# A change to a kernel

A Trainium2 kernel in Tile. Each change is traced through the code before it is run; then its result is given, and at the end why.

## The inputs

From the reference program:

~~~python
D_MODEL = 1024
BATCH = 1
SEQ = 512
DEPTH = 2
D_FF = 2816
NORM_EPS = 1e-6
FFN_RES_WEIGHT = 0.5
D_CONV = D_MODEL
CONV_WIDTH = 31
CONV_LN_EPS = 1e-5
MLA_HEADS = 8
Q_LORA = 512
KV_LORA = 256
QK_NOPE = 128
QK_ROPE = 64
V_HEAD = 128
ROPE_THETA = 10000.0
Q_BLOCK = 128
IN_COLS = 2 * D_CONV + Q_LORA + KV_LORA + QK_ROPE
OUT_COLS = D_CONV + MLA_HEADS * V_HEAD
RWKV_HEAD = 64
RWKV_HEADS = D_MODEL // RWKV_HEAD
DECAY_LORA = 64
AAA_LORA = 64
GATE_LORA = 128
RWKV_GN_EPS = 64e-5
N_SHIFT_MIX = 6
kernel_name = 'hybrid_conv_mla_rwkv7_macaron'
~~~

The reference program's inputs, by name, type and shape:

~~~text
x: float32 [1, 512, 1024]
positions: int32 [1, 512]
ffn_norm: float32 [2, 2, 1024]
ffn_w_gate: float32 [2, 2, 1024, 2816]
ffn_w_up: float32 [2, 2, 1024, 2816]
ffn_w_down: float32 [2, 2, 2816, 1024]
mix_norm_even: float32 [1, 1024]
w_in: float32 [1, 1024, 2880]
conv_w: float32 [1, 31, 1024]
conv_b: float32 [1, 1024]
conv_ln_g: float32 [1, 1024]
conv_ln_b: float32 [1, 1024]
q_norm: float32 [1, 512]
w_uq: float32 [1, 512, 1536]
kv_norm: float32 [1, 256]
w_ukv: float32 [1, 256, 2048]
w_out: float32 [1, 2048, 1024]
mix_norm_odd: float32 [1, 1024]
time_mu: float32 [1, 6, 1024]
w_r: float32 [1, 1024, 1024]
w_k: float32 [1, 1024, 1024]
w_v: float32 [1, 1024, 1024]
w_o: float32 [1, 1024, 1024]
w0: float32 [1, 1024]
w1: float32 [1, 1024, 64]
w2: float32 [1, 64, 1024]
a0: float32 [1, 1024]
a1: float32 [1, 1024, 64]
a2: float32 [1, 64, 1024]
g1: float32 [1, 1024, 128]
g2: float32 [1, 128, 1024]
k_k: float32 [1, 1024]
k_a: float32 [1, 1024]
r_k: float32 [1, 16, 64]
ln_x_g: float32 [1, 1024]
ln_x_b: float32 [1, 1024]
final_norm: float32 [1024]
~~~

## The kernel

This version passes the check below. Parts that the changes do not touch are left out, as marked.

~~~python
from contextlib import ExitStack, contextmanager
from itertools import zip_longest
import numpy as np
import concourse.bass as bass
import concourse.tile as tile
from concourse import mybir
from concourse.masks import make_identity
F32 = mybir.dt.float32
F32R = mybir.dt.float32r
I32 = mybir.dt.int32
AF = mybir.ActivationFunctionType
ALU = mybir.AluOpType
AX = mybir.AxisListType
P = 128
T = 512
D = 1024
KD = D // P
DFF = 2816
NJ = DFF // P
NORM_EPS = 1e-6
C = 64
NC = T // C
RAW, UNIT = 8, 4
PE_CONV = 4
CONV_STEPS = 1, 2, 5, 5, 5, 6, 6, 6, 6, 7
FIRST = 2
MIX_GROUPS = 1, 1, 1, 1, 1, 3
RWKV_GROUPS = 4, 4
PROJ_GROUPS = {"w_k": (2, 2, 2, 2), "w_r": (2, 2, 2, 2), "w_v": (2, 2, 2, 2)}
DECAY = float(np.exp(-0.5))
ROWS = slice(0, 64), slice(64, P)
class Weights:
    def __init__(self, k, src, nblocks, name):
        self.k, self.src, self.n, self.name = k, src, nblocks, name
        self.q = self.loaded = 0
        self.raws, self.raw, self.hi, self.lo = [], None, None, None
    def load(self):
        k, q = self.k, self.loaded
        u, c, m = q // 16, q % 16, min(RAW, self.n - q)
        raw = k.wpool.tile([P, RAW * P], F32, tag="raw", name=f"{self.name}r{q}", bufs=k.nraw)
        k.nc.sync.dma_start(out=raw[:, : m * P], in_=self.src[u, :, c * P : (c + m) * P])
        self.raws.append(raw)
        self.loaded += m
    def next(self, n=1):
        k, nc, q = self.k, self.k.nc, self.q
        if q % RAW == 0:
            if self.loaded == q:
                self.load()
            self.raw = self.raws.pop(0)
        if q % UNIT == 0:
            m = min(UNIT, self.n - q)
            part = self.raw[:, (q % RAW) * P : (q % RAW + m) * P]
            self.hi = k.wpool.tile([P, UNIT * P], F32R, tag="whi", name=f"{self.name}h{q}", bufs=k.nsplit)
            self.lo = k.wpool.tile([P, UNIT * P], F32R, tag="wlo", name=f"{self.name}l{q}", bufs=k.nsplit)
            nc.scalar.copy(out=self.hi[:, : m * P], in_=part)
            nc.vector.tensor_sub(self.lo[:, : m * P], part, self.hi[:, : m * P].bitcast(F32))
        self.q += n
        s = slice((q % UNIT) * P, (q % UNIT + n) * P)
        return self.hi[:, s], self.lo[:, s]
class Trunk:
    def __init__(self, tc, ctx, vecs):
        self.tc, self.nc = tc, tc.nc
        nc = self.nc
        self.cpool = ctx.enter_context(tc.tile_pool(name="consts", bufs=1))
        self.dram = ctx.enter_context(tc.tile_pool(name="scratch", bufs=1, space=bass.MemoryType.DRAM))
        self.vecs, self.vec = vecs, {}
        self.load_vectors(self.cpool, "norms")
        self.ident = self.cpool.tile([P, P], F32, name="ident")
        make_identity(nc, self.ident)
        self.ones = self.cpool.tile([P, P], F32, name="ones")
        nc.gpsimd.memset(self.ones, 1.0)
        self.mhalf = self.cpool.tile([P, 8], F32, name="mhalf")
        nc.scalar.activation(out=self.mhalf, in_=self.ones[:, 0:8], func=AF.Copy, scale=-0.5)
        self.rest_mu = self.cpool.tile([P, 6 * KD], F32, name="rest_mu")
        nc.vector.tensor_scalar(out=self.rest_mu, in0=self.col("time_mu", 0, 6 * KD), scalar1=-1.0, scalar2=1.0, op0=ALU.mult, op1=ALU.add)
        self.x = [self.cpool.tile([P, T], F32, name=f"x{f}") for f in range(KD)]
        self.n = 0
        self.nraw, self.nsplit = 3, 4
        self.wpool = ctx.enter_context(tc.tile_pool(name="weights", bufs=1))
        self.xpool = ctx.enter_context(tc.tile_pool(name="operands", bufs=1))
    @contextmanager
    def phase(self, name, bufs, banks):
        self.bufs = bufs
        with self.tc.tile_pool(name=name, bufs=1, reuse_waits="tile") as self.apool:
            with self.psum_banks(name, banks):
                yield
    @contextmanager
    def psum_banks(self, name, banks):
        self.banks = banks
        with self.tc.tile_pool(name=name + "_ps", bufs=1, space=bass.MemoryType.PSUM, reuse_waits="tile") as self.ps:
            yield
    def tile(self, name, tag="t", dt=F32, n=T):
        self.n += 1
        if tag == "xs":
            return self.xpool.tile([P, n], dt, tag=tag, name=f"{name}_{self.n}", bufs=16)
        return self.apool.tile([P, n], dt, tag=tag, name=f"{name}_{self.n}", bufs=self.bufs[tag])
    def small(self, name, n=4, dt=F32):
        self.n += 1
        return self.apool.tile([P, n], dt, tag=f"s{n}", name=f"{name}_{self.n}", bufs=self.bufs.get(f"s{n}", 8))
    def psum(self, name, tag="ps"):
        self.n += 1
        return self.ps.tile([P, T], F32, tag=tag, name=f"{name}_{self.n}", bufs=self.banks[tag])
    def col(self, name, k=0, n=1):
        part, c, _ = COLS[name]
        return self.vec[part][:, c + k : c + k + n]
    def load_vectors(self, pool, part):
        cols = PARTS[part]
        t = pool.tile([P, cols.stop - cols.start], F32, tag="vec", name="vec_" + part, bufs=1)
        self.nc.sync.dma_start(out=t, in_=self.vecs[:, cols])
        self.vec[part] = t
    def product(self, out, w, x, start, stop):
        nc = self.nc
        (wh, wl), (xh, xl) = w, x
        nc.tensor.matmul(out, lhsT=wh, rhs=xh, start=start, stop=False)
        nc.tensor.matmul(out, lhsT=wh, rhs=xl, start=False, stop=False)
        nc.tensor.matmul(out, lhsT=wl, rhs=xh, start=False, stop=stop)
    def split(self, src, name, tag):
        hi, lo = self.tile(name + "h", tag, F32R), self.tile(name + "l", tag, F32R)
        self.nc.scalar.copy(out=hi, in_=src)
        self.nc.vector.tensor_sub(lo, src, hi.bitcast(F32))
        return hi, lo
    def sum_squares(self, tiles, tag="t"):
        nc = self.nc
        sqs = []
        for x in tiles:
            sq = self.tile("sq", tag)
            nc.scalar.activation(out=sq, in_=x, func=AF.Square)
            if len(sqs) == 2:
                nc.vector.tensor_add(sqs[0], sqs[0], sqs.pop())
            sqs.append(sq)
        return sqs
    def token_mean(self, addends, count, tag="pt", eps=0.0):
        nc = self.nc
        ps = self.psum("tf", tag)
        for i, a in enumerate(addends):
            for b in range(4):
                nc.tensor.matmul(ps[:, b : b + 1], lhsT=a[:, b * P : (b + 1) * P], rhs=self.ones[:, 0:1],
                                 start=i + b == 0, stop=(i == len(addends) - 1), skip_group_check=True)
        m = self.small("tm")
        nc.vector.tensor_scalar(out=m, in0=ps[:, 0:4], scalar1=1.0 / count, scalar2=eps, op0=ALU.mult, op1=ALU.add)
        return m
    def inv_root(self, m, r=None):
        r = self.small("ir") if r is None else r
        self.nc.gpsimd.tensor_tensor(out=r, in0=m, in1=self.mhalf[:, 0:4], op=ALU.pow)
        return r
    def spread_psum(self, r, tag="t", bank="pt"):
        nc = self.nc
        dg = self.tile("dg", tag)
        for b in range(4):
            nc.vector.tensor_scalar_mul(dg[:, b * P : (b + 1) * P], self.ident, r[:, b : b + 1])
        ps = self.psum("bc", bank)
        nc.tensor.matmul(ps, lhsT=self.ones, rhs=dg, start=True, stop=True)
        return ps
    def await_norm(self, gain, last=False):
        self.n += 1
        self.gain, self.last, self.xs = gain, last, []
        self.squares = [self.cpool.tile([P, T], F32, tag="r", name=f"r{self.n}", bufs=2)]
    def finished(self, f):
        nc = self.nc
        g = self.col(self.gain, f)
        sq = self.tile("sq") if f else self.squares[0]
        if self.last:
            self.xs.append(self.tile("xg", "xs"))
        else:
            self.xs.append((self.tile("xh", "xs", F32R), self.tile("xl", "xs", F32R)))
# ... lines 166 to 175 left out
    def norm_column(self):
        rcol = self.cpool.tile([P, 4], F32, tag="rcol", name=f"rcol{self.n}", bufs=2)
        return self.inv_root(self.token_mean(self.squares, D, eps=NORM_EPS), rcol)
    def norm(self):
        rcol = self.norm_column()
        self.nc.vector.tensor_copy(self.squares[0], self.spread_psum(rcol))
        return self.squares[0], rcol
    def ffn(self, name, w_gu, w_down, coming, x=None, out=None):
        with self.phase(name, {"h": 2 * NJ, "t": 10}, {"ps": 6, "pt": 2}):
            gu = Weights(self, w_gu, 2 * NJ * KD, name + "gu")
            if x is not None:
                for f in range(KD):
                    self.nc.sync.dma_start(out=self.x[f], in_=x[:, f, :])
                    if f in (0, 2, 4):
                        gu.load()
                    self.finished(f)
            self.ffn_body(name, gu, w_down, coming, out)
    def dense_group(self, n, w, xs, tag="ps"):
        out = [self.psum("grp", tag) for _ in range(n)]
        for k, x in enumerate(xs):
            for ps in out:
                self.product(ps, w.next(), x, k == 0, k == len(xs) - 1)
        return out
    def ffn_body(self, name, gu, w_down, coming, out):
        nc = self.nc
        xs = self.xs
        dn = Weights(self, w_down, NJ * KD, name + "dn")
        first = self.dense_group(2 * FIRST, gu, xs)
        r, _ = self.norm()
        hs = []
        for j in range(NJ):
# ... lines 207 to 212 left out
            t = self.tile("t")
            nc.vector.tensor_mul(t, ps[0], r)
            s = self.tile("s")
            nc.scalar.activation(out=s, in_=t, func=AF.Silu)
            h = self.tile("h")
            nc.vector.tensor_mul(h, s, ps[1])
            hs.append(self.split(h, "h", "h"))
        self.await_norm(*coming)
        for f in range(KD):
            p = self.psum("d")
            self.dense(p, dn, hs)
            t = self.tile("t")
            nc.vector.scalar_tensor_tensor(out=t, in0=p, scalar=0.5, in1=r, op0=ALU.mult, op1=ALU.mult)
            nc.vector.tensor_add(self.x[f], self.x[f], t)
            self.finished(f)
            if self.last and f == 5:
                half = self.turned(0)
        if self.last:
            self.final(out, half)
    def rope_tables(self, pos):
        nc = self.nc
        pi = self.tile("pos", dt=I32)
        nc.sync.dma_start(out=pi, in_=pos.partition_broadcast(P))
        a, n, c = self.tile("ang"), self.tile("turn"), self.tile("red")
        self.cos, self.sin = self.tile("cos", "a"), self.tile("sin", "a")
        nc.vector.tensor_copy(a, pi)
        nc.vector.tensor_scalar_mul(a, a, self.col("inv_freq"))
        magic = 1.5 * 2.0**23
        nc.vector.tensor_scalar(out=n, in0=a, scalar1=1 / (2 * np.pi), scalar2=magic, op0=ALU.mult, op1=ALU.add)
        nc.vector.tensor_scalar_add(n, n, -magic)
        c1 = 6.28125
        c2 = float(np.float32(np.floor((2 * np.pi - c1) * 2**20) / 2**20))
        for part in (c1, c2, 2 * np.pi - c1 - c2):
            nc.vector.scalar_tensor_tensor(out=a, in0=n, scalar=-part, in1=a, op0=ALU.mult, op1=ALU.add)
        nc.vector.tensor_scalar(out=a, in0=a, scalar1=3.1415925, scalar2=-3.1415925, op0=ALU.min, op1=ALU.max)
        nc.vector.scalar_tensor_tensor(out=c, in0=a, scalar=-1.0, in1=a, op0=ALU.mult, op1=ALU.max)
        nc.scalar.activation(out=self.sin, in_=a, func=AF.Sin, scale=self.col("sign"))
        nc.scalar.activation(out=self.cos, in_=c, func=AF.Sin, scale=-1.0, bias=self.col("half_pi"))
    def rope(self, src, out):
        nc = self.nc
        sw, t = self.tile("sw"), self.tile("rt")
        nc.scalar.copy(out=sw[0:64, :], in_=src[64:128, :])
        nc.scalar.copy(out=sw[64:128, :], in_=src[0:64, :])
        nc.vector.tensor_mul(t, src, self.cos)
        nc.vector.tensor_mul(sw, sw, self.sin)
        nc.vector.tensor_add(out, t, sw)
    def latent(self, zs, gain, r, rcol):
        nc = self.nc
        m = self.token_mean(self.sum_squares(zs, "ln"), len(zs) * P, "pt")
        v, f = self.small("lv"), self.small("lf")
        nc.vector.tensor_mul(v, m, rcol)
        nc.vector.tensor_mul(v, v, rcol)
        nc.vector.tensor_scalar_add(v, v, NORM_EPS)
        nc.vector.tensor_mul(f, self.inv_root(v), rcol)
        rho = self.tile("rho", "ln")
        nc.vector.tensor_copy(rho, self.spread_psum(f, "ln", "pt"))
        out = []
        for k, z in enumerate(zs):
            nc.vector.scalar_tensor_tensor(out=z, in0=z, scalar=self.col(gain, k), in1=rho, op0=ALU.mult, op1=ALU.mult)
            out.append(self.split(z, "lat", "a"))
        return out
    def dense(self, out, w, xs):
        for i, x in enumerate(xs):
            self.product(out, w.next(), x, i == 0, i == len(xs) - 1)
    def mixer(self, pos, *args):
        with self.phase("mixer", {"a": 34, "cv": KD - PE_CONV, "ct": PE_CONV, "p": 10, "t": 5, "ln": 3, "s1": 12, f"s{3 * PE_CONV}": 1}, {"ps": 3, "sc": 2, "pt": 2, "wo": 1}):
            self.load_vectors(self.apool, "mixer")
            self.rope_tables(pos)
            self.conv_pad()
            self.causal_mask()
            self.mixer_body(*args)
    def causal_mask(self):
        nc = self.nc
        self.mask = self.apool.tile([P, T], F32, tag="mask", name="mask", bufs=1)
        nc.gpsimd.memset(self.mask, 0.0)
        nc.gpsimd.affine_select(out=self.mask[:, T - P :], in_=self.mask[:, T - P :], pattern=[[-1, P]],
                                compare_op=ALU.is_ge, fill=-1e30, base=0, channel_multiplier=1)
    def conv_pad(self):
        self.hd = self.dram.tile([PE_CONV, P, T + 3], F32, name="hd")
        z = self.small("pad", 3 * PE_CONV)
        self.nc.gpsimd.memset(z, 0.0)
        self.nc.sync.dma_start(out=self.hd[:, :, 0:3].rearrange("c p t -> p c t"), in_=z.rearrange("p (c t) -> p c t", t=3))
    def tap_weights(self, c):
        ws = []
        for g in range(2):
            d = self.tile("cd", "a").rearrange("p (m i) -> p m i", i=32)
            self.nc.vector.tensor_mul(d, self.col("conv_t", 32 * c + 16 * g, 16).unsqueeze(2).to_broadcast([P, 16, 32]),
                                      self.col("diag", 0, 32).unsqueeze(1).to_broadcast([P, 16, 32]))
            ws += [d[:, m] for m in range(16)]
        return ws
    def conv_taps(self, c, ws):
        nc = self.nc
        xs = []
        for g in range(4):
            src = self.hd[c, 32 * g : 32 * g + 32]
            xs.append(self.tile("cx", "xs"))
            self.nc.sync.dma_start(out=xs[g], in_=bass.AP(src.tensor, src.offset, [[1, 4], [T + 3, 32], [1, T]]))
        ps = self.psum("cv", "pt")
        for m in range(8):
            for g in range(4):
                nc.tensor.matmul(ps[32 * g : 32 * g + 32, 4 * m :], lhsT=ws[8 * g + m], rhs=xs[g][:, : T - 4 * m],
                                 start=m == 0, stop=m == 7, skip_group_check=True)
        out = self.tile("cv", "ct")
        nc.scalar.activation(out=out, in_=ps, func=AF.Identity, bias=self.col("conv_b", c))
        return out
    def mixer_body(self, w_in, w_uq, w_uk, w_uv, w_out_attn, w_out_conv, coming):
        nc = self.nc
        scale = (128 + 64) ** -0.5
        xs = self.xs
        w = Weights(self, w_in, 23 * KD, "win")
        z = []
        first = self.dense_group(3, w, xs)
        r, rcol = self.norm()
        for i in range(6):
            if i < 3:
                ps = first[i]
            else:
                ps = self.psum("lat")
                self.dense(ps, w, xs)
            z.append(self.tile("z", "a"))
            nc.scalar.copy(out=z[i], in_=ps)
        ps = self.psum("kpe")
        self.dense(ps, w, xs)
        kr = self.tile("kr")
        nc.vector.tensor_mul(kr, ps, r)
        self.rope(kr, kr)
        kpe = []
        for par in range(2):
            kpe.append(self.tile("kpe", "a"))
            nc.vector.tensor_scalar_mul(kpe[par], kr, self.col("parity", par))
        hc = []
        taps = [self.tap_weights(0)]
        for c in range(KD):
            if c == 0:
                xq = self.latent(z[:4], "q_norm", r, rcol)
                xkv = self.latent(z[4:], "kv_norm", r, rcol)
            pa, pg = self.psum("ca"), self.psum("cg", "sc")
            self.dense(pa, w, xs)
            self.dense(pg, w, xs)
            t = self.tile("gl")
            nc.vector.tensor_mul(t, pg, r)
            nc.scalar.activation(out=t, in_=t, func=AF.Tanh, scale=0.5)
            nc.vector.scalar_tensor_tensor(out=t, in0=t, scalar=1.0, in1=r, op0=ALU.add, op1=ALU.mult)
            h = self.tile("hc", "a") if c >= PE_CONV else t
            nc.vector.scalar_tensor_tensor(out=h, in0=pa, scalar=0.5, in1=t, op0=ALU.mult, op1=ALU.mult)
            hc.append(h)
            if c < PE_CONV:
                self.nc.sync.dma_start(out=self.hd[c, :, 3:], in_=h)
        wv = Weights(self, w_uv, 16, "wuv")
        v = [[None] * 2 for _ in range(4)]
        for g in range(2):
            wb = [wv.next(4) for _ in range(2)]
            for b in range(4):
                ps = self.psum("v")
                for k in range(2):
                    xh, xl = (a[:, b * P : (b + 1) * P] for a in xkv[k])
                    wh, wl = wb[k]
# ... lines 370 to 372 left out
                v[b][g] = self.tile("v", "a")
                nc.scalar.copy(out=v[b][g], in_=ps)
        wq, wk = Weights(self, w_uq, 12 * 4, "wuq"), Weights(self, w_uk, 16, "wuk")
        def scores(h):
            nonlocal qpe
            if h % 2 == 0:
                ps = self.psum("qpe")
                self.dense(ps, wq, xq)
                qpe = self.tile("qpe", "p")
                self.rope(ps, qpe)
            psq, psk = self.psum("qn"), self.psum("kn")
            self.dense(psq, wq, xq)
            self.dense(psk, wk, xkv)
            qn, kn = self.tile("qn", "p"), self.tile("kn", "p")
            nc.scalar.copy(out=qn, in_=psq)
            nc.scalar.copy(out=kn, in_=psk)
            out = []
            for i in range(4):
                n, q = (i + 1) * P, slice(i * P, (i + 1) * P)
                ps = self.psum("sc", "sc")
                nc.tensor.matmul(ps[:, :n], lhsT=qn[:, q], rhs=kn[:, :n], start=True, stop=False)
                nc.tensor.matmul(ps[:, :n], lhsT=qpe[:, q], rhs=kpe[h % 2][:, :n], start=False, stop=True)
                p = self.tile("p", "p")
                low, den = self.small("low", 1), self.small("den", 1)
                nc.vector.tensor_tensor_reduce(out=p[:, :n], in0=ps[:, :n], in1=self.mask[:, T - n :], scale=-scale,
                                               scalar=3e38, op0=ALU.add, op1=ALU.min, accum_out=low)
                nc.scalar.activation(out=p[:, :n], in_=p[:, :n], func=AF.Exp, scale=-1.0, bias=low, accum_out=den)
                nc.vector.reciprocal(den, den)
                nc.scalar.activation(out=p[:, :n], in_=p[:, :n], func=AF.Copy, scale=den)
                out.append(p)
            return out
        def values(h, probs):
            po = self.psum("o")
            for i, p in enumerate(probs):
                n, q = (i + 1) * P, slice(i * P, (i + 1) * P)
                pt = self.psum("pt", "pt")
                for b in range(i + 1):
                    nc.tensor.transpose(pt[:, b * P : (b + 1) * P], p[:, b * P : (b + 1) * P], self.ident)
                pT = self.tile("pT")
                nc.scalar.copy(out=pT[:, :n], in_=pt[:, :n])
                for b in range(i + 1):
                    nc.tensor.matmul(po[:, q], lhsT=v[b][h // 4][:, (h % 4) * P : (h % 4 + 1) * P],
                                     rhs=pT[:, b * P : (b + 1) * P], start=(b == 0), stop=(b == i))
            return self.split(po, "o", "xs")
        qpe, os = None, []
        probs = scores(0)
        cs = [self.conv_taps(c, taps[c] if c < len(taps) else self.tap_weights(c)) for c in range(PE_CONV)]
        conv = self.conv_out(hc, cs, w_out_conv)
        for h in range(8):
            after = scores(h + 1) if h < 7 else None
            os.append(values(h, probs))
            probs = after
            for _ in range(CONV_STEPS.count(h)):
                next(conv)
        for _ in conv:
            pass
        wo = Weights(self, w_out_attn, KD * KD, "woa")
        self.await_norm(*coming)
        self.close(wo, os, MIX_GROUPS, "ps")
    def close(self, w, xs, groups, tag, old=None):
        f = 0
        for n in groups:
            for ps in self.dense_group(n, w, xs, tag):
                self.nc.vector.tensor_add(self.x[f], (old or self.x)[f], ps)
                self.finished(f)
                f += 1
    def conv_out(self, hc, cs, w_out):
        nc = self.nc
        for c in range(PE_CONV, KD):
            a = self.tile("cv", "cv")
            nc.vector.tensor_scalar(out=a, in0=hc[c], scalar1=self.col("conv_w", 31 * c + 30), scalar2=self.col("conv_b", c),
                                    op0=ALU.mult, op1=ALU.add)
            for s in range(1, 31):
                nc.vector.scalar_tensor_tensor(out=a[:, s:], in0=hc[c][:, : T - s], scalar=self.col("conv_w", 31 * c + 30 - s),
                                               in1=a[:, s:], op0=ALU.mult, op1=ALU.add)
            cs.append(a)
        yield
        mu = self.spread_psum(self.token_mean(cs, D, "wo"), "ln", "wo")
        for a in cs:
            nc.vector.tensor_sub(a, a, mu)
        rs = self.spread_psum(self.inv_root(self.token_mean(self.sum_squares(cs, "ln"), D, "wo", 1e-5)), "ln", "wo")
        ys = []
        for c, a in enumerate(cs):
            nc.vector.scalar_tensor_tensor(out=a, in0=a, scalar=self.col("conv_ln_g", c), in1=rs, op0=ALU.mult, op1=ALU.mult)
            nc.scalar.activation(out=a, in_=a, func=AF.Silu, bias=self.col("conv_ln_b", c))
            ys.append(self.split(a, "cy", "a"))
        yield
        wo = Weights(self, w_out, KD * KD, "woc")
        for f in range(KD):
            ps = self.psum("wo", "wo")
            self.dense(ps, wo, ys)
            nc.vector.tensor_add(self.x[f], self.x[f], ps)
            yield
    def time_mix(self, src, coming):
        bufs = {"t": 13, "s": 6, "mx": 2, "q": 4, "so0": 2, "so1": 2, "m": 3}
        with self.phase("rwkv", bufs, {"ps": 2, "xy": 4, "pt": 2}):
            self.load_vectors(self.apool, "rwkv")
            self.recur(*self.time_mix_inputs(src), coming)
    def keep(self, name, dt=F32, n=T):
        return self.apool.tile([P, n], dt, tag=name, name=name, bufs=1)
    def time_mix_inputs(self, src):
        nc = self.nc
        def derived(name, src, mul, add):
            out = self.keep(name, n=src.shape[1])
            nc.vector.tensor_scalar(out=out, in0=src, scalar1=mul, scalar2=add, op0=ALU.mult, op1=ALU.add)
            return out
        self.half_w0 = derived("half_w0", self.col("w0", 0, KD), 0.5, 0.0)
# ... lines 480 to 483 left out
        self.resets = self.apool.tile([P, T], F32, tag="resets", name="resets", bufs=1)
# ... lines 485 to 489 left out
        self.kbd = self.dram.tile([NC, 2, P, 4, 2, C], F32, name="kbd")
        self.ard = self.dram.tile([NC // 2, 4, P, 2, 2, 2 * C], F32, name="ard")
        self.ebd, self.ud = (self.dram.tile([NC // 2, 2, P, 4, 2 * C], F32, name=n) for n in ("ebd", "ud"))
        self.ld = [self.dram.tile([C, 2, 4, NC, C], F32, name=f"ld{g}") for g in range(2)]
        self.td = [self.dram.tile([P, 32, 32], F32, name=f"td{g}") for g in range(2)]
        self.tnd = [self.dram.tile([64, 32, 32], F32, name=f"tnd{g}") for g in range(2)]
        spill = self.dram.tile([KD, P, T], F32, name="spill")
        for k in range(KD):
            self.nc.sync.dma_start(out=spill[k], in_=self.x[k])
        hid, hg = self.lora_hidden(src["w_lora1"])
        xn = self.x
        w = {n: Weights(self, src[n], m, n) for n, m in
             (("w_r", 64), ("w_k", 64), ("w_v", 64), ("w_o", 64), ("w_g2", 8))}
        high = self.tc.high_priority
# ... lines 504 to 508 left out
        raw, *wa = (self.tile("wa", "q", dt, n=KD * P) for dt in (F32, F32R, F32R))
        self.nc.sync.dma_start(out=raw, in_=src["w_wa"])
        nc.scalar.copy(out=wa[0], in_=raw)
        nc.vector.tensor_sub(wa[1], raw, wa[0].bitcast(F32))
        vectors = []
# ... lines 514 to 521 left out
        for f in range(KD):
            ps = next(r)
            with high():
                self.readout(f, self.receptance(f, ps, self.tile("ro", "s")))
# ... lines 526 to 534 left out
    def gates(self, hg, w):
        nc = self.nc
        self.gate = []
        for f in range(KD):
            ps = self.psum("g2", "xy")
            self.product(ps, w.next(), hg, True, True)
            if f % 2 == 0:
                self.gate.append(self.tile("gate", "q", n=2 * T).rearrange("p (f t) -> p f t", f=2))
            nc.scalar.activation(out=self.gate[f // 2][:, f % 2], in_=ps, func=AF.Copy, scale=self.col("ln_x_g", f))
            nc.vector.scalar_tensor_tensor(out=self.ys[f], in0=self.ys[f], scalar=self.col("ln_x_b", f), in1=ps, op0=ALU.add, op1=ALU.mult)
    def time_mix_output(self, w, spill, coming):
        nc = self.nc
        old = []
        for k in range(KD):
            old.append(self.tile("xo"))
            self.nc.sync.dma_start(out=old[k], in_=spill[k])
        gated = []
        for f in range(KD):
            gated.append(self.split(self.ys[f], "yo", "xs"))
        self.await_norm(*coming)
        self.close(w, gated, RWKV_GROUPS, "xy", old)
    def project(self, xn, m, w, groups):
        xs = []
        for n in groups:
            out = [self.psum("pr", "xy") for _ in range(n)]
            for k in range(KD):
                if len(xs) <= k:
                    xs.append(self.mix_tile(xn, m, k))
                for ps in out:
                    self.product(ps, w.next(), xs[k], k == 0, k == KD - 1)
            yield from out
    def mix_tile(self, xn, i, k):
        c = KD * i + k
        nc = self.nc
        hi, lo = (self.tile(n, "xs", F32R) for n in ("xmh", "xml"))
        t = self.tile("mx", "mx")
        nc.scalar.activation(out=t, in_=xn[k], func=AF.Copy, scale=self.rest_mu[:, c : c + 1])
        nc.vector.scalar_tensor_tensor(out=t[:, 1:], in0=xn[k][:, : T - 1], scalar=self.col("time_mu", c), in1=t[:, 1:],
                                       op0=ALU.mult, op1=ALU.add)
        nc.scalar.copy(out=hi, in_=t)
        nc.vector.tensor_sub(lo, t, hi.bitcast(F32))
        return hi, lo
    def decays(self, f, w, hid):
        nc = self.nc
        pw, pa = self.psum("w", "xy"), self.psum("a", "xy")
        for n, (wp, hp) in enumerate(((0, 0), (0, 1), (1, 0))):
# ... lines 581 to 583 left out
        s, a, gate, nkk = (self.tile(n) for n in ("s", "a", "gate", "nkk"))
# ... lines 585 to 599 left out
        pd, be = self.pb[:, f, :T], self.pb[:, f, T:]
# ... lines 601 to 603 left out
        nc.scalar.copy(out=e.rearrange("p (h v) -> p h v", v=64), in_=n.unsqueeze(2).to_broadcast([P, 8, 64]))
# ... lines 605 to 618 left out
        nc.scalar.copy(out=a, in_=self.chunk_products(be, nkk))
        for j in range(2):
            self.nc.sync.dma_start(out=self.ld[g][:, j, i], in_=a[ROWS[1 - j]].rearrange("p (c t) -> p c t", c=NC))
    def receptance(self, f, pr, ro):
        nc = self.nc
        nc.vector.scalar_tensor_tensor(out=self.ys[f], in0=pr, scalar=self.col("r_k", f), in1=self.ys[f], op0=ALU.mult, op1=ALU.mult)
        nc.vector.tensor_mul(ro, pr, self.pb[:, f, :T])
        return ro
    def readout(self, f, ro):
        nc = self.nc
        self.by_chunk(self.ard[:, f // 2, :, f % 2, 1], ro)
        eb = self.tile("eb", "s")
        nc.vector.tensor_mul(eb.rearrange("p (c t) -> p c t", c=NC), self.chunk_products(self.pb[:, f, T:], ro).rearrange("p (c t) -> p c t", c=NC),
                             self.col("mask", C, C).unsqueeze(1).to_broadcast([P, NC, C]))
        self.by_chunk(self.ebd[:, f // 4, :, f % 4], eb)
    def by_chunk(self, out, t):
        self.nc.sync.dma_start(out=out.rearrange("c p t -> p c t"), in_=t.rearrange("p (c t) -> p c t", c=out.shape[0]))
    def chunk_products(self, a, b):
        ps = self.psum("ab")
        for c in range(NC):
            t = slice(c * C, c * C + C)
            for j in range(2):
                self.nc.tensor.matmul(ps[ROWS[1 - j], t], lhsT=a[ROWS[j], t], rhs=b[ROWS[j], t], start=True, stop=True)
        return ps
    def solve(self, g):
        nc = self.nc
        lt = self.tile("ls", "q", n=1024).rearrange("p (s t) -> p s t", s=32)
        tt = self.tile("ts", "q", n=1024).rearrange("p (s t) -> p s t", s=32)
# ... lines 647 to 651 left out
        for j in range(31):
            shape = [P, j + 1, 31 - j]
            o = self.tile("so", f"so{g}", n=256)[:, : (j + 1) * (31 - j)].rearrange("p (s t) -> p s t", s=j + 1)
# ... lines 655 to 657 left out
        for h in range(4):
            t = slice(8 * h, 8 * h + 8)
            tn = self.tile("tn", f"so{g}", n=256).rearrange("p (t s) -> p t s", s=32)
            nc.scalar.copy(out=tn[0:64], in_=tt[0:64, :, t].rearrange("p s t -> p t s"))
            self.nc.sync.dma_start(out=self.tnd[g][:, t], in_=tn[0:64])
    def merge(self, g):
        nc = self.nc
        us = [self.tile("u", "q", n=2 * T).rearrange("p (x t) -> p x t", t=C) for _ in range(2)]
# ... lines 666 to 671 left out
        lq, tq, uq, zq = (self.tile(n).rearrange("p (x t) -> p x t", t=32) for n in ("lq", "tq", "uq", "zq"))
# ... lines 673 to 677 left out
        ps = self.psum("z")
# ... lines 679 to 682 left out
        nc.scalar.copy(out=zq.rearrange("p x t -> p (x t)"), in_=ps)
# ... lines 684 to 692 left out
    def values(self, f, pv):
# ... lines 694 to 697 left out
        vf = self.tile("vf")
        nc.scalar.copy(out=vf, in_=pv)
        ps = self.psum("vt")
# ... lines 701 to 708 left out
        ps = self.psum("bo", "pt")
        nc.tensor.matmul(ps, lhsT=self.col("same", 0, P), rhs=self.ys[f], start=True, stop=True)
        y = self.ys[f]
        nc.vector.tensor_mul(y, vf, ps)
    def head_sums(self, x):
        ps = self.psum("hs")
        for b in range(4):
            self.nc.tensor.matmul(ps[:, 2 * b : 2 * b + 2], lhsT=x[:, b * P : (b + 1) * P], rhs=self.col("same", 0, P)[:, ::64],
                                  start=True, stop=True)
        return ps[:, 0:8]
    def lora_hidden(self, w_lora):
        nc = self.nc
        raw = [self.wpool.tile([P, RAW * P], F32, tag="raw", name=f"wl1_{h}", bufs=self.nraw) for h in range(2)]
# ... lines 722 to 724 left out
        for k in range(KD):
            w = raw[k // 4][:, (k % 4) * 256 : (k % 4 + 1) * 256]
            for shift in range(2):
                wm = self.wpool.tile([P, UNIT * P], F32R, tag=("whi", "wlo")[shift], name=f"wm{k}{shift}", bufs=self.nsplit)
# ... lines 729 to 743 left out
        t = self.tile("hid")
        hid, gate = ([self.keep(n + p, F32R) for p in "hl"] for n in ("hid", "hg"))
        def combine(t, cur, prev):
            before = self.tile("hp")
            nc.vector.tensor_mul(t, cur, r)
            nc.vector.tensor_mul(before, prev, r)
            nc.vector.tensor_add(t[:, 1:], t[:, 1:], before[:, : T - 1])
        combine(t, *hs[:2])
        nc.scalar.activation(out=t[0:64], in_=t[0:64], func=AF.Tanh)
        nc.scalar.copy(out=hid[0], in_=t)
        nc.vector.tensor_sub(hid[1], t, hid[0].bitcast(F32))
        t = self.tile("hg")
# ... lines 756 to 758 left out
        nc.scalar.copy(out=gate[0], in_=t)
        nc.vector.tensor_sub(gate[1], t, gate[0].bitcast(F32))
        return hid, gate
    def recur(self, hg, w, spill, coming):
# ... lines 763 to 771 left out
        def load(p, b):
            ar = [self.tile("ar", "xs").rearrange("p (i j t) -> p i j t", i=2, j=2) for _ in range(2)]
            eb = self.tile("ebt", "xs").rearrange("p (i t) -> p i t", i=4)
            for t, src in ((ar[0], self.ard[p, 2 * b]), (ar[1], self.ard[p, 2 * b + 1]), (eb, self.ebd[p, b])):
                self.nc.sync.dma_start(out=t, in_=src)
            loaded[b] = ar, eb
        def load_inverse(p, b):
            inverse[b] = self.tile("ut", "xs").rearrange("p (i t) -> p i t", i=4)
            self.nc.sync.dma_start(out=inverse[b], in_=self.ud[p, b])
        def half(t, r=slice(0, P)):
            return t[r, 0:256].rearrange("p (i v) -> p i v", i=4)
        def before(c, b):
            kb = self.tile("kb", "s").rearrange("p (i j t) -> p i j t", i=4, j=2)
# ... lines 785 to 792 left out
            bt = self.tile("bt")
# ... lines 794 to 797 left out
            m = half(self.tile("m", "m", n=256))
            ps = ps.rearrange("p (i t) -> p i t", i=4)
            def mask(r, part):
                return self.col("mask", C * part, C)[r].unsqueeze(1).to_broadcast([r.stop - r.start, 4, C])
# ... lines 802 to 811 left out
        def chain(c, b, ar, kb, bt, xy):
# ... lines 813 to 817 left out
            y, sq, xp = self.tile("y"), self.tile("ysq"), self.tile("xp")
# ... lines 819 to 846 left out
            for i, j, r, x in pairs:
                nc.tensor.matmul(xv[hi, i, j], lhsT=kb[:, i, j], rhs=self.uv[:, 4 * b + i, c, j], start=False, stop=True,
                                 skip_group_check=True)
            for j in range(2):
                nc.scalar.copy(out=half(y, ROWS[j]), in_=xv[hi, :, j])
            nc.scalar.activation(out=half(sq), in_=half(y), func=AF.Square)
            n = self.small("gn", 4)
            nc.vector.tensor_reduce(out=n, in_=half(sq), axis=AX.X, op=ALU.add)
            nc.vector.tensor_scalar(out=n, in0=n, scalar1=1.0 / 64, scalar2=64e-5, op0=ALU.mult, op1=ALU.add)
            self.inv_root(n, n)
            nc.vector.tensor_mul(half(y), half(y), n.unsqueeze(2).to_broadcast([P, 4, 64]))
            ys[c, b] = y
        def after(c, b):
            yt, y = self.psum("yt", "pt"), ys.pop((c, b))
            for r in ROWS:
                for i in range(4):
                    nc.tensor.matmul(yt[r, 64 * i : 64 * i + 64], lhsT=y[r, 64 * i : 64 * i + 64], rhs=self.ident[r, r], start=True, stop=True,
                                     is_transpose=r.start == 0)
            g = self.tile("gy")
            fs, ts = slice(4 * b, 4 * b + 4), slice(c * C, c * C + C)
            for i in range(2):
                nc.vector.tensor_mul(half(g)[:, 2 * i : 2 * i + 2], half(yt)[:, 2 * i : 2 * i + 2], self.gate[2 * b + i][:, :, ts])
            nc.vector.tensor_add(self.yall[:, fs, ts], self.yall[:, fs, ts], half(g))
        ready, ys = {(0, b): before(0, b) for b in range(2)}, {}
        self.gates(hg, w["w_g2"])
        for c in range(NC):
            if c + 1 < NC:
                ready.update({(c + 1, b): before(c + 1, b) for b in range(2)})
            for _ in zip_longest(*(chain(c, b, *ready.pop((c, b))) for b in range(2))):
                pass
            for n in (c - 1, c) if c == NC - 1 else (c - 1,) if c else ():
                for b in range(2):
                    after(n, b)
        self.time_mix_output(w["w_o"], spill, coming)
    def turned(self, h):
        ps = [self.psum("xt", "ps" if h == 0 or b < 3 else "pt") for b in range(4)]
        for i in range(4):
            for b in range(4):
                self.nc.tensor.transpose(ps[b][:, i * P : (i + 1) * P], self.xs[4 * h + i][:, b * P : (b + 1) * P], self.ident)
        return ps
    def final(self, out, ps):
        nc = self.nc
        r = self.norm_column()
        ps += self.turned(1)
        for i, p in enumerate(ps):
            h, b = i // 4, i % 4
            y = self.tile("y")
            if i % 2:
                nc.scalar.activation(out=y, in_=p, func=AF.Copy, scale=r[:, b : b + 1])
            else:
                nc.vector.tensor_scalar_mul(y, p, r[:, b : b + 1])
            nc.sync.dma_start(out=out[b * P : (b + 1) * P, h * T : (h + 1) * T], in_=y)
def trunk(tc, ins, out):
    with ExitStack() as ctx:
        k = Trunk(tc, ctx, ins["vecs"])
        k.await_norm("ffn_norm00")
        k.ffn("ffn00", ins["gu00"], ins["dn00"], ("mix_norm_even",), ins["x"])
        k.mixer(ins["positions"], *(ins[n] for n in ("w_in", "w_uq", "w_uk", "w_uv", "w_out_attn", "w_out_conv")), ("ffn_norm01",))
        k.ffn("ffn01", ins["gu01"], ins["dn01"], ("ffn_norm10",))
        k.ffn("ffn10", ins["gu10"], ins["dn10"], ("mix_norm_odd",))
        k.time_mix(ins, ("ffn_norm11",))
        k.ffn("ffn11", ins["gu11"], ins["dn11"], ("final_norm", True), out=out)
COLS = {}
PARTS = {
    "norms": [(f"ffn_norm{l}{i}", KD) for l in range(2) for i in range(2)] + [(n, KD) for n in ("final_norm", "mix_norm_even", "mix_norm_odd")] + [("time_mu", 6 * KD)],
    "mixer": [("conv_w", 31 * KD), ("conv_t", 32 * PE_CONV), ("diag", 32), ("conv_b", KD), ("conv_ln_g", KD), ("conv_ln_b", KD), ("q_norm", 4),
              ("kv_norm", 2), ("inv_freq", 1), ("sign", 1), ("half_pi", 1), ("parity", 2)],
    "rwkv": [("w0", KD), ("a0", KD), ("k_k", KD), ("k_a", KD), ("r_k", KD),
             ("ln_x_g", KD), ("ln_x_b", KD), ("mask", P), ("center", P), ("same", P)],
}
def _col_layout():
    n = 0
    for part, names in PARTS.items():
        start = n
        for name, width in names:
            COLS[name] = part, n - start, n
            n += width
        PARTS[part] = slice(start, n)
    return n
NCOLS = _col_layout()
def pack_vectors(inp):
    v = np.zeros((P, NCOLS), np.float32)
    def put(name, rows):
        a = np.asarray(rows, np.float32)
        v[:, COLS[name][2] : COLS[name][2] + a.shape[1]] = a
    def channels(name, a):
        put(name, np.asarray(a).reshape(-1, P).T)
    for l in range(2):
        for i in range(2):
            channels(f"ffn_norm{l}{i}", inp["ffn_norm"][l, i])
    for name in ("mix_norm_even", "conv_b", "conv_ln_g", "conv_ln_b", "q_norm", "kv_norm"):
        channels(name, inp[name][0])
    put("conv_w", np.asarray(inp["conv_w"][0]).T.reshape(KD, P, 31).transpose(1, 0, 2).reshape(P, -1))
    taps = np.pad(np.asarray(inp["conv_w"][0]), ((1, 0), (0, 0)))[::-1].reshape(8, 4, KD, 4, 32)[:, ::-1, :PE_CONV]
    put("conv_t", taps.transpose(1, 4, 2, 3, 0).reshape(P, -1))
    put("diag", np.arange(P)[:, None] % 32 == np.arange(32)[None, :])
    for name in ("mix_norm_odd", "w0", "a0", "k_k", "k_a", "r_k", "ln_x_g", "ln_x_b"):
        channels(name, inp[name][0])
    channels("time_mu", inp["time_mu"][0])
    channels("final_norm", inp["final_norm"])
    p = np.arange(P)
    s, t = p[:, None] % C, np.arange(C)[None, :]
    put("mask", np.concatenate([s < t, s <= t], 1))
    same = p[:, None] // 64 == p[None, :] // 64
    put("center", np.eye(P) - same / 64)
    put("same", same)
    freq = np.float32(1) / (np.float32(10000) ** (np.arange(0, 64, 2, dtype=np.float32) / np.float32(64)))
    put("inv_freq", freq[p % 32][:, None])
    put("sign", np.where(p < 64, -1.0, 1.0)[:, None])
    put("half_pi", np.full((P, 1), np.pi / 2))
    put("parity", np.stack([(p // 32) % 2 == 0, (p // 32) % 2 == 1], 1))
    return v
def pack_blocks(blocks):
    out = np.zeros((-(-len(blocks) // 16), P, 2048), np.float32)
    for q, b in enumerate(blocks):
        out[q // 16, :, (q % 16) * P : (q % 16 + 1) * P] = b
    return out
def grouped(outputs, nk, *sizes):
    n = 0
    while n < len(outputs):
        size, *sizes = sizes or [1]
        yield from ((k, o) for k in range(nk) for o in outputs[n : n + size])
        n += size
def pack_weights(inp):
    def block(w, k, c):
        return w[k * P : (k + 1) * P, c * P : (c + 1) * P]
    out = {}
    for l in range(2):
        for i in range(2):
            g, u, d = (np.asarray(inp[n][l, i]) for n in ("ffn_w_gate", "ffn_w_up", "ffn_w_down"))
            gu = [(w, j) for j in range(NJ) for w in (g, u)]
            out[f"gu{l}{i}"] = pack_blocks([block(w, k, j) for k, (w, j) in grouped(gu, KD, 2 * FIRST)])
            out[f"dn{l}{i}"] = pack_blocks([block(d, j, f) for f in range(KD) for j in range(NJ)])
    w = np.asarray(inp["w_in"][0])
    half = np.arange(32)
    kpe = 2816 + np.concatenate([half, half, 32 + half, 32 + half])
    cols = [np.arange(2048 + i * P, 2048 + (i + 1) * P) for i in range(6)] + [kpe]
    for c in range(KD):
        cols += [np.arange(c * P, (c + 1) * P), np.arange(1024 + c * P, 1024 + (c + 1) * P)]
    out["w_in"] = pack_blocks([w[k * P : (k + 1) * P][:, c] for k, c in grouped(cols, KD, 3)])
    w = np.asarray(inp["w_uq"][0])
    cols = []
    for pair in range(4):
        a, b = 2 * pair * 192, (2 * pair + 1) * 192
        cols.append(np.concatenate([a + 128 + half, b + 128 + half, a + 160 + half, b + 160 + half]))
        cols += [a + np.arange(P), b + np.arange(P)]
    out["w_uq"] = pack_blocks([w[k * P : (k + 1) * P][:, c] for c in cols for k in range(4)])
    w = np.asarray(inp["w_ukv"][0])
    out["w_uk"] = pack_blocks([block(w, k, 2 * h) for h in range(8) for k in range(2)])
    out["w_uv"] = pack_blocks([block(w, k, 2 * (4 * g + h) + 1) for g in range(2) for k in range(2) for h in range(4)])
    w = np.asarray(inp["w_out"][0])
    out["w_out_attn"] = pack_blocks([block(w, 8 + k, f) for k, f in grouped(list(range(KD)), KD, *MIX_GROUPS)])
    out["w_out_conv"] = pack_blocks([block(w, k, f) for f in range(KD) for k in range(KD)])
    for n in ("w_r", "w_k", "w_v"):
        w = np.asarray(inp[n][0])
        out[n] = pack_blocks([block(w, k, c) for k, c in grouped(list(range(KD)), KD, *PROJ_GROUPS[n])])
    w = np.asarray(inp["w_o"][0])
    out["w_o"] = pack_blocks([block(w, k, f) for k, f in grouped(list(range(KD)), KD, *RWKV_GROUPS)])
    w = np.concatenate([np.asarray(inp[n][0]) for n in ("w1", "a1", "g1")], 1)
    out["w_lora1"] = np.ascontiguousarray(w.reshape(2, 4, P, 256).transpose(2, 0, 1, 3).reshape(P, 2, 1024))
    w = np.concatenate([np.asarray(inp[n][0]) for n in ("w2", "a2")], 0)
# ... lines 1008 to 1011 left out
def kernel(**inputs):
    import concourse.bacc as bacc
    from concourse.bass_utils import run_bass_kernel_spmd
    inp = {k: np.asarray(v) for k, v in inputs.items()}
# ... lines 1016 to 1020 left out
    ins = {k: nc.dram_tensor(k, a.shape, mybir.dt.from_np(a.dtype), kind="ExternalInput").ap() for k, a in arrays.items()}
    out = nc.dram_tensor("out", (T, D), F32, kind="ExternalOutput").ap()
# ... lines 1023 to 1027 left out
~~~

## The check

Each version is built for the chip and then run in the instruction-level simulator with its race detector on. The run must end, and the outputs must be finite and agree with the reference within bounds. A version can fail by a data race, a semaphore race, a deadlock, NaN or inf, wrong values, a read of memory that it has not written, or a refusal by the build. The simulator fills memory that was never written with NaN and refuses most reads of bytes that still belong to an earlier tile. Tile gives a tile its slot at its first write; tiles of one tag take their slots in the order in which the code first writes them, while other ready work may be reordered; a deadlock over slots is found when the kernel is built.

## Change 1, to the kernel above

~~~diff
--- before.py
+++ after.py
@@ -22,7 +22,8 @@
 NC = T // C
 RAW, UNIT = 8, 4
 PE_CONV = 4
-CONV_STEPS = 1, 2, 5, 5, 5, 6, 6, 6, 6, 7
+DVE_CONV = KD - PE_CONV
+CONV_STEPS = 0, 1, 2, 3, 3, 4, 5, 5, 6, 7
 FIRST = 2
 MIX_GROUPS = 1, 1, 1, 1, 1, 3
 RWKV_GROUPS = 4, 4
@@ -275,7 +276,7 @@
         for i, x in enumerate(xs):
             self.product(out, w.next(), x, i == 0, i == len(xs) - 1)
     def mixer(self, pos, *args):
-        with self.phase("mixer", {"a": 34, "cv": KD - PE_CONV, "ct": PE_CONV, "p": 10, "t": 5, "ln": 3, "s1": 12, f"s{3 * PE_CONV}": 1}, {"ps": 3, "sc": 2, "pt": 2, "wo": 1}):
+        with self.phase("mixer", {"a": 28, "cv": DVE_CONV, "ct": PE_CONV, "cx": 1, "cd": 1, "p": 10, "t": 5, "ln": 3, "s1": 12, f"s{6 * PE_CONV}": 1}, {"ps": 3, "sc": 2, "pt": 2, "wo": 1}):
             self.load_vectors(self.apool, "mixer")
             self.rope_tables(pos)
             self.conv_pad()
@@ -288,32 +289,38 @@
         nc.gpsimd.affine_select(out=self.mask[:, T - P :], in_=self.mask[:, T - P :], pattern=[[-1, P]],
                                 compare_op=ALU.is_ge, fill=-1e30, base=0, channel_multiplier=1)
     def conv_pad(self):
-        self.hd = self.dram.tile([PE_CONV, P, T + 3], F32, name="hd")
-        z = self.small("pad", 3 * PE_CONV)
+        self.hd = self.dram.tile([PE_CONV, P, 2, T // 2 + 3], F32, name="hd")
+        z = self.small("pad", 6 * PE_CONV)
         self.nc.gpsimd.memset(z, 0.0)
-        self.nc.sync.dma_start(out=self.hd[:, :, 0:3].rearrange("c p t -> p c t"), in_=z.rearrange("p (c t) -> p c t", t=3))
-    def tap_weights(self, c):
-        ws = []
-        for g in range(2):
-            d = self.tile("cd", "a").rearrange("p (m i) -> p m i", i=32)
-            self.nc.vector.tensor_mul(d, self.col("conv_t", 32 * c + 16 * g, 16).unsqueeze(2).to_broadcast([P, 16, 32]),
-                                      self.col("diag", 0, 32).unsqueeze(1).to_broadcast([P, 16, 32]))
-            ws += [d[:, m] for m in range(16)]
-        return ws
-    def conv_taps(self, c, ws):
-        nc = self.nc
-        xs = []
-        for g in range(4):
-            src = self.hd[c, 32 * g : 32 * g + 32]
-            xs.append(self.tile("cx", "xs"))
-            self.nc.sync.dma_start(out=xs[g], in_=bass.AP(src.tensor, src.offset, [[1, 4], [T + 3, 32], [1, T]]))
+        for c in range(PE_CONV):
+            self.nc.sync.dma_start(out=self.hd[c, :, :, 0:3], in_=z[:, 6 * c : 6 * c + 6].rearrange("p (f t) -> p f t", f=2))
+    def conv_taps(self, c):
+        nc = self.nc
+        n, row = T // 2, T // 2 + 3
+        d = self.tile("cd", "cd", n=1024)
+        nc.vector.tensor_mul(d.rearrange("p (m i) -> p m i", i=16), self.col("conv_t", 64 * c, 64).unsqueeze(2).to_broadcast([P, 64, 16]),
+                             self.col("diag", 0, 16).unsqueeze(1).to_broadcast([P, 64, 16]))
+        x = self.tile("cx", "cx", n=8 * n)
+        for g in range(8):
+            src = self.hd[c, 16 * g : 16 * g + 16]
+            nc.sync.dma_start(out=x[:, n * g : n * g + n], in_=bass.AP(src.tensor, src.offset, [[2 * row, 16], [1, 4], [row, 2], [1, n]]))
         ps = self.psum("cv", "pt")
-        for m in range(8):
-            for g in range(4):
-                nc.tensor.matmul(ps[32 * g : 32 * g + 32, 4 * m :], lhsT=ws[8 * g + m], rhs=xs[g][:, : T - 4 * m],
-                                 start=m == 0, stop=m == 7, skip_group_check=True)
+        for half in range(2):
+            for m in range(4):
+                for i in range(4):
+                    g = 4 * half + i
+                    nc.tensor.matmul(ps[32 * i : 32 * i + 32, n * half + 4 * m : n * half + n], lhsT=d[:, 128 * g + 32 * m : 128 * g + 32 * m + 32],
+                                     rhs=x[:, n * g : n * g + n - 4 * m], start=m == 0, stop=m == 3, skip_group_check=True)
+        e = self.tile("ce", "t")
+        nc.scalar.copy(out=e, in_=ps)
+        ps = self.psum("cp", "pt")
+        for f in range(2):
+            for half in range(2):
+                nc.tensor.matmul(ps[ROWS[half], n * f : n * f + n], lhsT=self.col("pick", 64 * f, 64), rhs=e[:, n * half : n * half + n],
+                                 start=True, stop=True, skip_group_check=True)
         out = self.tile("cv", "ct")
-        nc.scalar.activation(out=out, in_=ps, func=AF.Identity, bias=self.col("conv_b", c))
+        nc.scalar.activation(out=out.rearrange("p (u f) -> p f u", f=2), in_=ps.rearrange("p (f u) -> p f u", f=2), func=AF.Identity,
+                             bias=self.col("conv_b", DVE_CONV + c))
         return out
     def mixer_body(self, w_in, w_uq, w_uk, w_uv, w_out_attn, w_out_conv, coming):
         nc = self.nc
@@ -340,8 +347,7 @@
         for par in range(2):
             kpe.append(self.tile("kpe", "a"))
             nc.vector.tensor_scalar_mul(kpe[par], kr, self.col("parity", par))
-        hc = []
-        taps = [self.tap_weights(0)]
+        hc, cs = [], []
         for c in range(KD):
             if c == 0:
                 xq = self.latent(z[:4], "q_norm", r, rcol)
@@ -353,11 +359,15 @@
             nc.vector.tensor_mul(t, pg, r)
             nc.scalar.activation(out=t, in_=t, func=AF.Tanh, scale=0.5)
             nc.vector.scalar_tensor_tensor(out=t, in0=t, scalar=1.0, in1=r, op0=ALU.add, op1=ALU.mult)
-            h = self.tile("hc", "a") if c >= PE_CONV else t
-            nc.vector.scalar_tensor_tensor(out=h, in0=pa, scalar=0.5, in1=t, op0=ALU.mult, op1=ALU.mult)
-            hc.append(h)
-            if c < PE_CONV:
-                self.nc.sync.dma_start(out=self.hd[c, :, 3:], in_=h)
+            if c < DVE_CONV:
+                hc.append(self.tile("hc", "a"))
+                nc.vector.scalar_tensor_tensor(out=hc[c], in0=pa, scalar=0.5, in1=t, op0=ALU.mult, op1=ALU.mult)
+            else:
+                pa, t = (x.rearrange("p (u f) -> p f u", f=2) for x in (pa, t))
+                h = self.tile("hp").rearrange("p (f u) -> p f u", f=2)
+                nc.vector.scalar_tensor_tensor(out=h, in0=pa, scalar=0.5, in1=t, op0=ALU.mult, op1=ALU.mult)
+                self.nc.sync.dma_start(out=self.hd[c - DVE_CONV, :, :, 3:], in_=h)
+                cs.append(self.conv_taps(c - DVE_CONV))
         wv = Weights(self, w_uv, 16, "wuv")
         v = [[None] * 2 for _ in range(4)]
         for g in range(2):
@@ -416,7 +426,6 @@
             return self.split(po, "o", "xs")
         qpe, os = None, []
         probs = scores(0)
-        cs = [self.conv_taps(c, taps[c] if c < len(taps) else self.tap_weights(c)) for c in range(PE_CONV)]
         conv = self.conv_out(hc, cs, w_out_conv)
         for h in range(8):
             after = scores(h + 1) if h < 7 else None
@@ -438,14 +447,14 @@
                 f += 1
     def conv_out(self, hc, cs, w_out):
         nc = self.nc
-        for c in range(PE_CONV, KD):
-            a = self.tile("cv", "cv")
+        cs = [self.tile("cv", "cv") for _ in range(DVE_CONV)] + cs
+        for c in range(DVE_CONV):
+            a = cs[c]
             nc.vector.tensor_scalar(out=a, in0=hc[c], scalar1=self.col("conv_w", 31 * c + 30), scalar2=self.col("conv_b", c),
                                     op0=ALU.mult, op1=ALU.add)
             for s in range(1, 31):
                 nc.vector.scalar_tensor_tensor(out=a[:, s:], in0=hc[c][:, : T - s], scalar=self.col("conv_w", 31 * c + 30 - s),
                                                in1=a[:, s:], op0=ALU.mult, op1=ALU.add)
-            cs.append(a)
         yield
         mu = self.spread_psum(self.token_mean(cs, D, "wo"), "ln", "wo")
         for a in cs:
@@ -909,7 +918,7 @@
 COLS = {}
 PARTS = {
     "norms": [(f"ffn_norm{l}{i}", KD) for l in range(2) for i in range(2)] + [(n, KD) for n in ("final_norm", "mix_norm_even", "mix_norm_odd")] + [("time_mu", 6 * KD)],
-    "mixer": [("conv_w", 31 * KD), ("conv_t", 32 * PE_CONV), ("diag", 32), ("conv_b", KD), ("conv_ln_g", KD), ("conv_ln_b", KD), ("q_norm", 4),
+    "mixer": [("conv_w", 31 * KD), ("conv_t", 64 * PE_CONV), ("diag", 16), ("pick", P), ("conv_b", KD), ("conv_ln_g", KD), ("conv_ln_b", KD), ("q_norm", 4),
               ("kv_norm", 2), ("inv_freq", 1), ("sign", 1), ("half_pi", 1), ("parity", 2)],
     "rwkv": [("w0", KD), ("a0", KD), ("k_k", KD), ("k_a", KD), ("r_k", KD),
              ("ln_x_g", KD), ("ln_x_b", KD), ("mask", P), ("center", P), ("same", P)],
@@ -937,9 +946,14 @@
     for name in ("mix_norm_even", "conv_b", "conv_ln_g", "conv_ln_b", "q_norm", "kv_norm"):
         channels(name, inp[name][0])
     put("conv_w", np.asarray(inp["conv_w"][0]).T.reshape(KD, P, 31).transpose(1, 0, 2).reshape(P, -1))
-    taps = np.pad(np.asarray(inp["conv_w"][0]), ((1, 0), (0, 0)))[::-1].reshape(8, 4, KD, 4, 32)[:, ::-1, :PE_CONV]
-    put("conv_t", taps.transpose(1, 4, 2, 3, 0).reshape(P, -1))
-    put("diag", np.arange(P)[:, None] % 32 == np.arange(32)[None, :])
+    q, m, f = np.ogrid[:8, :4, :2]
+    back = 8 * m + 6 + f - q
+    taps = np.pad(np.asarray(inp["conv_w"][0])[::-1], ((0, 1), (0, 0)))[np.where((back < 0) | (back > 30), 31, back)]
+    taps = taps.reshape(8, 4, 2, KD, 8, 16)[:, :, :, DVE_CONV:]
+    put("conv_t", taps.transpose(5, 0, 3, 4, 1, 2).reshape(P, -1))
+    i = np.arange(P)
+    put("diag", i[:, None] // 8 == np.arange(16)[None, :])
+    put("pick", (i // 16 % 2 * 64 + i // 32 * 16 + i % 16)[:, None] == i[None, :])
     for name in ("mix_norm_odd", "w0", "a0", "k_k", "k_a", "r_k", "ln_x_g", "ln_x_b"):
         channels(name, inp[name][0])
     channels("time_mu", inp["time_mu"][0])
~~~

### Trace

1. Hunks in order.
 - Constants: `DVE_CONV = 4`; `CONV_STEPS` becomes `0, 1, 2, 3, 3, 4, 5, 5, 6, 7`.
 - Phase: tag "a" 34 → 28; new tags "cx" and "cd" (one slot each); the pad tile becomes s24.
 - `conv_pad`: `hd` is now [4, P, 2, 259], with the pad written by four DMAs.
 - `conv_taps`: one diagonal tile, eight gather DMAs, 32 matmuls, a copy, four "pick" matmuls; two "pt" banks and one "t" tile.
 - `mixer_body`: PE channels are now c = 4..7, with taps called inside the projection loop.
 - `conv_out`: channels 0..3 on the Vector engine, PE results appended.
 - Tables: `conv_t` 256 columns, `diag` 16, `pick` 128, repacked.

2. Do the taps compute the convolution? Partition p = 8i + q, with q = 2·dq + phase from `[[2 * row, 16], [1, 4], [row, 2], [1, n]]`. Row entry 3+u' holds time 2u'+phase, so x[p, u] is time 2u + q − 6. Output (u, f) at shift m reads x at u − 4m, so the distance back is 8m + 6 + f − q, which equals `back`. Distances −1 and 31 go to the zero row 31; weights are reversed, so back b takes weight 30 − b, as in `31 * c + 30 - s`. Skipped columns u < 4m would read time ≤ −1, which is zero. The values agree.

3. Do the rows land right? `conv_t` column g·8 + 2m + f expands by 16, so `d[:, 128 * g + 32 * m ...]` has columns 16f + i. Output partition 32i' + 16f + ii maps through `pick` to 64f + 16i' + ii; slice `64 * f` gives row 16i' + ii, and `ROWS[half]` adds 64. That is channel 16(4·half + i') + ii. The output write `p (u f) -> p f u` restores time 2u + f. Correct.

4. Does a start flag hurt a neighbour? Half 1's m = 0 matmul clears bits over the bank × quadrant that half 0 also used. The Trainium skill's PSUM page says only bits are cleared, not data; half 0's m = 3 was already issued, and matmuls complete in program order, so its sums stand. The pick matmuls are single-shot groups, with the same answer.

5. Are the bytes written before the reads? Row entries 0..2 come from the pad DMAs, 3..258 from `self.hd[c - DVE_CONV, :, :, 3:]` in the same trip, ahead of `conv_taps`. The last source element is dq 3 + 255 = 258, inside the row. The gather source has four unmergeable dims against a [128, 256] destination; the passing code's had three. Whether the builder takes four is not stated by the Trainium skill and stays a residual risk.

6. Does it fit? Mixer phase in bytes per partition: consts about 22,210; weights 12,288 + 16,384 = 28,672; operands 32,768. The phase pool: vec 2,752, a 57,344, cv 8,192, ct 8,192, cx 8,192, cd 4,096, p 20,480, t 10,240, ln 6,144, smalls 736, mask 2,048 = 128,416. The total is about 212,066 against about 212,800. The printed allocations fit, by about 0.7 KiB.

7. Do 28 slots suffice for tag "a"? Life spans:
 - cos, sin: 2, until the `rope` in `scores(6)`.
 - kpe: 2, xq: 8, xkv: 4, all until `scores(7)`.
 - z: 6, gone after `latent`.
 - hc: 4, until the Vector taps end.
 - v: 8; group 0 until `values(3)`, group 1 until `values(7)`.

 Before cy, the peak is 2 + 2 + 8 + 4 + 4 + 8 = 28, which just fits. At the split `ys.append(self.split(a, "cy", "a"))` hc is gone and 24 are live: 4 slots are free. The eight cy pairs need 16 together, since every output f reads all of ys.

8. Can the other tiles be freed while cy waits? Generator steps: h = 0 Vector taps, h = 1 the cy splits, h = 2 output f0, h = 3 f1 and f2, h = 4 f3. Work that needs no "a" slot may run on, so `scores(3)`, `scores(4)` and `values(3)` can finish, freeing v group 0. That makes 8 slots: ys[0..3] exist, ys[4..7] do not.

9. Can `scores(5)` then run, to lead on to freeing cos, sin, xq and xkv? Its `wq.next()` needs a "whi" slot, and tiles of that tag are first written in code order, after woc's for f0, f1 and f2. Each f takes two units; `nsplit` is 4.
 - f0 unit 0 (k = 0..3) meets ys[0..3] and is released.
 - f0 unit 1 needs ys[4..7] and is held.
 - f1 units 0 and 1 cannot be used: tag "wo" has one bank, held by f0's unfinished sum.
 - f2 unit 0 takes the fourth slot; f2 unit 1 finds none.

 `scores(5)` stands behind f2 unit 1. So f0 waits for ys[4], ys[4] for an "a" slot, that slot for `scores(6)`, `scores(7)` or `values(7)`, those for `scores(5)`, and that for f0. The cycle closes.

10. Does the old code escape the same count? With 34 slots, 10 are free at cy, 4 more come after `values(3)`, and cos and sin go in `scores(6)`, which is written at h = 5 before the first woc step there: 16 exactly. The old outputs began only at h = 5. The count method agrees with the passing version; the change cut six slots and moved the outputs to h = 2 as well.

11. Could left-out `mixer_body` lines free slots? They stand in the v matmul loop (370 to 372), between the printed weight slices and the printed copy into `v[b][g]`; the spans above rest on printed uses in `scores` and `values`.

12. Forecast: the tap arithmetic, PSUM flags and space hold. The cycle of step 9 does not depend on schedule, as it follows from slot counts and tag order, and should be found at the build as a deadlock over slots. A refusal of the four-dim gather is possible but rests on no printed line, so it ranks below.

Verdict before the run: it deadlocks (chance of passing: 6 in 100).

### Result

The version deadlocked.

~~~text
DeadlockException: Deadlock detected!
Tile wo_552_5002 (needed by I-5009, InstMatmult from kernel.py::115) is waiting for a slot of tag 'wo' of pool 'mixer_ps' (bufs=1); all of that tag's slots are held by wo_516_4828.
Tile cyh_477_4701 (needed by I-4703, InstTensorCopy from kernel.py::120) is waiting for a slot of tag 'a' of pool 'mixer' (bufs=28); all of that tag's slots are held by cos_227_2783, cyh_469_4677, cyh_471_4683, cyh_473_4689, cyh_475_4695, cyl_470_4678, cyl_472_4684, cyl_474_4690, cyl_476_4696, kpe_250_3091, kpe_251_3093, lath_264_3134, lath_266_3139, lath_268_3144, lath_270_3149, lath_282_3186, lath_284_3191, latl_265_3135, latl_267_3140, latl_269_3145, latl_271_3150, latl_283_3187, latl_285_3192, sin_228_2784, v_351_4082, v_353_4091, v_355_4100, v_357_4109.
Tile woch16_5041 (needed by I-5043, InstTensorCopy from kernel.py::56) is waiting for a slot of tag 'whi' of pool 'weights' (bufs=4); all of that tag's slots are held by woch12_5021, woch4_4847, woch8_5005, wukh8_4911.
Tile wocr24_5182 (needed by I-5183, InstDMACopy from kernel.py::42) is waiting for a slot of tag 'raw' of pool 'weights' (bufs=3); all of that tag's slots are held by wocr16_5039, wukr8_4909, wuqr32_5076.
If the tiles on a line above must be live at the same time, raise bufs= for their tag or give some of them another tag.
  line 1037, in kernel: with tile.TileContext(nc, schedule_with_timeline_sim=True) as tc:
~~~

## Trying a fix

Step 9 already found this cycle. Line 1 is f1 behind f0 in the one "wo" bank; line 2 is ys[4] facing 28 full "a" slots: 8 cy, 12 latent, 4 v, cos, sin and 2 kpe; line 3 is f2's second unit without a "whi" slot. The early outputs in `CONV_STEPS` set it off.

~~~diff
--- before.py
+++ after.py
@@ -24,5 +24,5 @@
 PE_CONV = 4
 DVE_CONV = KD - PE_CONV
-CONV_STEPS = 0, 1, 2, 3, 3, 4, 5, 5, 6, 7
+CONV_STEPS = 0, 1, 6, 6, 6, 6, 7, 7, 7, 7
 FIRST = 2
 MIX_GROUPS = 1, 1, 1, 1, 1, 3
~~~

The outputs now stand behind `scores(7)`, so no woc unit precedes wuq or wuk. The 4 free slots, 4 from v group 0, 2 from cos and sin and 14 from xq, xkv and kpe make 24, and cy needs 16. No tile is added, so the total stays about 0.7 KiB below the limit. What remains is a fault that the deadlock hid, such as the four-dimensional gather or a race; the traced tap values agree, so passing is likely. Chance of passing: 85 in 100.

The patched version was refused by the build.

~~~text
ValueError: Unable to balance aps with more than 3 dims for APs cx_307_3578 and hd_2796 with shapes [128, 1, 1, 256] and [16, 4, 2, 256]; aps [[2048, 128], [1, 1], [1, 1], [1, 256]] and [[518, 16], [1, 4], [259, 2], [1, 256]]
  Generated at kernel.py:306
  line 1037, in kernel: with tile.TileContext(nc, schedule_with_timeline_sim=True) as tc:
~~~

### A second try, on top of the first

The first try's cause held: the build gets past the deadlock, and a second fault that it hid now shows, the one that step 5 left as a residual risk. In `conv_taps` each of the eight gathers reads `[[2 * row, 16], [1, 4], [row, 2], [1, n]]`, printed as steps 518, 1, 259 and 1. The shift dimension stands between channel and phase, so no two dimensions merge, while the limit is 3. The change's new gather line set it off. One repair is a partition order that merges. With phase before shift, 16 steps of 518 and 2 of 259 become 32 steps of 259, leaving `[[row, 32], [1, 4], [1, n]]`. Partition 8i + q then holds phase q // 4 and shift q % 4, so `back` must subtract 2 * (q % 4) + q // 4. More DMAs per phase would need stepped partitions; this order needs none.

~~~diff
--- before.py
+++ after.py
@@ -304,5 +304,5 @@
         for g in range(8):
             src = self.hd[c, 16 * g : 16 * g + 16]
-            nc.sync.dma_start(out=x[:, n * g : n * g + n], in_=bass.AP(src.tensor, src.offset, [[2 * row, 16], [1, 4], [row, 2], [1, n]]))
+            nc.sync.dma_start(out=x[:, n * g : n * g + n], in_=bass.AP(src.tensor, src.offset, [[row, 32], [1, 4], [1, n]]))
         ps = self.psum("cv", "pt")
         for half in range(2):
@@ -948,5 +948,5 @@
     put("conv_w", np.asarray(inp["conv_w"][0]).T.reshape(KD, P, 31).transpose(1, 0, 2).reshape(P, -1))
     q, m, f = np.ogrid[:8, :4, :2]
-    back = 8 * m + 6 + f - q
+    back = 8 * m + 6 + f - 2 * (q % 4) - q // 4
     taps = np.pad(np.asarray(inp["conv_w"][0])[::-1], ((0, 1), (0, 0)))[np.where((back < 0) | (back > 30), 31, back)]
     taps = taps.reshape(8, 4, 2, KD, 8, 16)[:, :, :, DVE_CONV:]
~~~

The source now has three dimensions, as the passing kernel's gather had, against the same kind of two-dimensional tile. The reads stay the same, 32 rows of 259 entries with last index 3 + 255 = 258. Each channel keeps its eight partitions, so `diag` and `pick` still hold, and `back` follows the new order. Slots and space do not change. A later refusal or a numerical fault could still be hidden, but the pad and `hp` DMAs have at most three dimensions, so passing is likely. Chance of passing: 87 in 100.

The patched version passed the check.

The run confirms that the deadlock and the refused gather are both gone; it did not run on a chip. The patch cures both faults for the check, but gives up the overlap of the conv outputs with heads 2 to 5: they now start at h = 6, later than the h = 5 of the passing kernel. Whether h = 5 would do with 28 slots was not run. In the first try, "line 3 is f2's second unit" is false: `woch16_5041` is f2's first unit, `woch20` would be its second.

## Why change 1 failed

The deciding rule comes from the check's text: a tile gets its slot at its first write, and tiles of one tag are first written in code order. Before the change, 34 slots in "a" and outputs from h = 5 gave all cy pairs room.

The second fault has its own rule, from the build's message: a DMA whose access patterns cannot be balanced within three dimensions is refused. The earlier gather had three.

On a chip. The build stops while the instructions are being ordered, so no program exists and nothing reaches a chip.

The trace in hindsight. Steps 7 to 9 decided it. In step 9, "f2 unit 0 takes the fourth slot" is false: the message shows a wuk unit, `wukh8_4911`, in that slot, and f2 unit 0 is the one refused; the cycle is otherwise the same. Step 7 keeps both kpe tiles until `scores(7)`; by `kpe[h % 2]` the first is last read in `scores(6)`, which leaves the cycle as it is. For the same reason "16 exactly" in step 10 is false: the old code had 17 slots for cy after `scores(6)`, one more than it needed. The risk that step 5 named, and that step 12 ranked below the deadlock, was real: the build refused the four-dimensional gather once the deadlock was gone. The patched version passed with phase and shift exchanged inside each channel's eight partitions, so the order q = 2·dq + phase of step 2 was not run, while the row placement of step 3, the flags of step 4 and the fit of step 6 stood. Step 11 rested partly on left-out lines.

To carry over. When a change cuts the slots of a tag or moves a consumer earlier, count the live tiles of that tag at the point where a group must be complete, and check whether the consumer's weight tiles then queue ahead of the work that would free slots. Count also the dimensions of each new DMA access pattern after merging: one deadlock can hide a refusal.
